# A change to a kernel

A Trainium2 kernel in Tile. Each change is traced through the code before it is run; then its result is given, and at the end why.

## The inputs

From the reference program:

~~~python
D_MODEL = 1024
BATCH = 1
SEQ = 256
DEPTH = 2
HEAD_DIM = 64
BLOCK = 128
NORM_EPS = 1e-6
FOX_HEADS = 4
FORGET_BIAS_MEAN = 2.0
SWA_Q_HEADS = 4
SWA_KV_HEADS = 2
SWA_GROUP = SWA_Q_HEADS // SWA_KV_HEADS
SWA_WINDOW = 128
MLA_HEADS = 4
MLA_Q_LORA = 256
MLA_KV_LORA = 128
MLA_NOPE_DIM = 64
MLA_ROPE_DIM = 32
MLA_V_DIM = 64
ROPE_THETA = 10000.0
DIL_HEADS = 4
DIL_PATTERNS = ((128, 1), (512, 4), (2048, 16))
MIX_WIDTH = (FOX_HEADS + SWA_Q_HEADS + DIL_HEADS) * HEAD_DIM + MLA_HEADS * MLA_V_DIM
IN_SIZES = (
    FOX_HEADS * HEAD_DIM, FOX_HEADS * HEAD_DIM, FOX_HEADS * HEAD_DIM, FOX_HEADS,
    SWA_Q_HEADS * HEAD_DIM, SWA_KV_HEADS * HEAD_DIM, SWA_KV_HEADS * HEAD_DIM,
    MLA_Q_LORA, MLA_KV_LORA, MLA_ROPE_DIM,
    DIL_HEADS * HEAD_DIM, DIL_HEADS * HEAD_DIM, DIL_HEADS * HEAD_DIM,
)
N_IN = sum(IN_SIZES)
FFN_DIM = 3584
N_EXPERTS = 8
TOP_K = 2
N_DENSE = (DEPTH + 1) // 2
N_MOE = DEPTH // 2
_drawn_inputs = setup_inputs
def setup_inputs(seed: int = 0) -> dict:
    key = jax.random.key(seed)
    ks = jax.random.split(key, 24)
    f32 = jnp.float32
    def nrm(k, shape, fan_in):
        return jax.random.normal(k, shape, f32) * fan_in ** -0.5
    def gain(k, shape):
        return 1.0 + 0.02 * jax.random.normal(k, shape, f32)
    x = jax.random.normal(ks[0], (BATCH, SEQ, D_MODEL), f32)
    start = jax.random.randint(ks[1], (BATCH, 1), 0, 1024, dtype=jnp.int32)
    positions = start + jnp.arange(SEQ, dtype=jnp.int32)[None, :]
    return {
        "x": x,
        "positions": positions,
        "attn_norm": gain(ks[2], (DEPTH, D_MODEL)),
        "w_in": nrm(ks[3], (DEPTH, D_MODEL, N_IN), D_MODEL),
        "b_forget": FORGET_BIAS_MEAN + 0.1 * jax.random.normal(ks[4], (DEPTH, FOX_HEADS), f32),
        "mla_q_norm": gain(ks[5], (DEPTH, MLA_Q_LORA)),
        "w_q_up": nrm(ks[6], (DEPTH, MLA_Q_LORA, MLA_HEADS * (MLA_NOPE_DIM + MLA_ROPE_DIM)), MLA_Q_LORA),
        "mla_kv_norm": gain(ks[7], (DEPTH, MLA_KV_LORA)),
        "w_kv_up": nrm(ks[8], (DEPTH, MLA_KV_LORA, MLA_HEADS * (MLA_NOPE_DIM + MLA_V_DIM)), MLA_KV_LORA),
        "sinks": 0.5 * jax.random.normal(ks[9], (DEPTH, SWA_Q_HEADS), f32),
        "w_out": nrm(ks[10], (DEPTH, MIX_WIDTH, D_MODEL), MIX_WIDTH),
        "ffn_norm": gain(ks[11], (DEPTH, D_MODEL)),
        "dense_w_gate": nrm(ks[12], (N_DENSE, D_MODEL, FFN_DIM), D_MODEL),
        "dense_w_up": nrm(ks[13], (N_DENSE, D_MODEL, FFN_DIM), D_MODEL),
        "dense_w_down": nrm(ks[14], (N_DENSE, FFN_DIM, D_MODEL), FFN_DIM),
        "router": nrm(ks[15], (N_MOE, D_MODEL, N_EXPERTS), D_MODEL),
        "moe_w_gate": nrm(ks[16], (N_MOE, N_EXPERTS, D_MODEL, FFN_DIM), D_MODEL),
        "moe_w_up": nrm(ks[17], (N_MOE, N_EXPERTS, D_MODEL, FFN_DIM), D_MODEL),
        "moe_w_down": nrm(ks[18], (N_MOE, N_EXPERTS, FFN_DIM, D_MODEL), FFN_DIM),
        "final_norm": gain(ks[19], (D_MODEL,)),
    }
def setup_inputs(seed=0):
    import zlib
    import numpy as np
    out = dict(_drawn_inputs(seed))
    spreads = {}
    factors = {'mla_q_norm': 8.0, 'mla_kv_norm': 4.32, 'final_norm': 2.839}
    for name, (base, spread) in spreads.items():
        noise = np.random.default_rng([zlib.crc32(name.encode()), seed]).standard_normal(out[name].shape)
        drawn = base * np.exp(spread * noise) if base else spread * noise
        out[name] = jnp.asarray(drawn.astype(out[name].dtype))
    for name, factor in factors.items():
        out[name] = (out[name] * factor).astype(out[name].dtype)
    return out
~~~

## The kernel

This version passes the check below. Parts that the changes do not touch are left out, as marked.

~~~python
import math
from collections import deque
from contextlib import ExitStack
import numpy as np
import concourse.bass as bass
import concourse.tile as tile
from concourse import mybir
from concourse._compat import with_exitstack
F32 = mybir.dt.float32
F16 = mybir.dt.float16
BF16 = mybir.dt.bfloat16
I32 = mybir.dt.int32
U32 = mybir.dt.uint32
AF = mybir.ActivationFunctionType
OP = mybir.AluOpType
PSUM = bass.MemoryType.PSUM
P = 128
D = 1024
S = 256
NT = 2
KD = 8
DEPTH = 2
HD = 64
F = 3584
FC = 512
NCH = F // FC
NE = 8
EPS = 1e-6
N_IN = 2468
BIG = 1e30
SW = 512.0
SH = 16.0
# ... lines 33 to 38 stand in the diff
    d = (t[:, None] + P - np.arange(S)[None, :]).astype(np.float64)
    bias = np.zeros((P, 9, S))
    bias[:, 0] = np.where(d >= 0, 0.0, BIG)
    for i in range(4):
        bias[:, 1 + i] = np.where((d >= 0) & (d <= 127), 2.0 ** -(i + 1) * d, BIG)
        n = (d <= 128) * 1.0 + (d % 4 == 0) + (d % 16 == 0)
        ok = (d >= 0) & (n > 0)
        bias[:, 5 + i] = np.where(ok, 2.0 ** -(i + 5) * d - np.log(np.where(ok, n, 1.0)), BIG)
    ident = np.eye(P)
    tri = t[:, None] <= t[None, :]
    before = t[:, None] < t[None, :]
    iota = np.broadcast_to(t[None, :] + 1, (P, P))
    half = 16
    invf = np.float32(10000.0) ** (-np.arange(half, dtype=np.float32) / np.float32(half))
    c = np.concatenate(
        [ident, np.ones((P, P)), iota, np.broadcast_to(invf[None, :], (P, half)), tri, np.ones((P, P)), before], 1
# ... lines 55 to 57 left out
def hybrid_trunk_kernel(ctx: ExitStack, tc: tile.TileContext, a: dict, out: bass.AP, dbg=None):
    nc = tc.nc
    te, ve, se, ge = nc.tensor, nc.vector, nc.scalar, nc.gpsimd
    cst = ctx.enter_context(tc.tile_pool(name="cst", bufs=1))
    stgp = ctx.enter_context(tc.tile_pool(name="stgp", bufs=N_STG))
    cvtp = ctx.enter_context(tc.tile_pool(name="cvtp", bufs=N_CVT))
    com = ctx.enter_context(tc.tile_pool(name="com", bufs=1))
    ext = ctx.enter_context(tc.tile_pool(name="ext", bufs=1))
# ... lines 66 to 72 stand in the diff
        turn[kind] += 1
# ... lines 74 to 96 stand in the diff
    for layer in range(DEPTH):
# ... lines 98 to 115 stand in the diff
            self.loaded = self.split = self.low = self.used = 0
            self.stage, self.place, self.high, self.ready = {}, {}, {}, {}
            self.held = self.later = False
            self.last = []
            self.ahead = self.most = ahead
            self.brisk = 0
# ... lines 122 to 128 stand in the diff
                self.stage[u] = stg
                self.loaded += 1
            elif place is None and self.last:
                self.last.pop()()
        def high_part(self, u, c):
            se.activation(self.high[u][:, c], self.stage[u][:, c], AF.Copy, scale=SW)
        def low_part(self, u, lo, c):
            ve.scalar_tensor_tensor(lo[:, c], self.stage[u][:, c], SW, self.high[u][:, c], op0=OP.mult, op1=OP.subtract)
        def split_next(self):
# ... lines 138 to 143 stand in the diff
            if u >= len(self.units) - self.brisk:
                self.low_until(u)
                lo = self.part_tiles[1](u)
                for c in (slice(0, m // 2), slice(m // 2, m)):
                    self.high_part(u, c)
                    self.low_part(u, lo, c)
                self.low_done(lo)
            else:
# ... lines 152 to 170 stand in the diff
            self.load_next(self.place.pop(u))
        def get(self, later=0):
            while self.split <= self.used + later:
                self.split_next()
# ... lines 175 to 182 stand in the diff
                self.ahead = min(self.ahead + 1, self.most)
            self.go()
        def go(self):
            while not self.held and self.split < min(len(self.units), self.used + self.ahead):
                self.split_next()
            if self.split == len(self.units):
                self.low_until(self.split)
        def hold(self, on):
            self.held = on
            if on:
                self.low_until(self.split)
            else:
                self.go()
    parts = (
        lambda u: cvtp.tile([P, 2080], F16, tag="hi", name=f"hi{u}"),
        lambda u: cvtp.tile([P, 2080], F16, tag="lo", name=f"lo{u}"),
    )
    def stage_tile(u, place):
        if place:
            return (ext if place[0] == "e" else com).tile([P, 2048], F32, tag=place, name=f"stg{u}")
        return stgp.tile([P, 2080], F32, tag="stg", name=f"stg{u}")
    stream = [Stream(units, stage_tile, parts, N_CVT - 1)]
    stream[0].ahead = 3
    stream[0].brisk = 9
    def unit():
        return stream[0].get()
    def unit_done():
        stream[0].done()
    def hold(on):
        stream[0].hold(on)
    def spread(ap, n):
        return bass.AP(tensor=ap.tensor, offset=ap.offset, ap=[[0, P], [1, n]])
    def early_tile(layer):
        return ext.tile([P, 2048], F32, tag="e0", name=f"early_{layer}")
# ... lines 217 to 226 left out
        src = a["w_kv_up"][layer].rearrange("p (h c) -> p h c", h=4)
# ... lines 228 to 230 left out
    first = ctx.enter_context(ExitStack())
# ... lines 232 to 234 left out
    mid0 = ext.tile([P, 2048], F32, tag="e1", name="mid_0")
    gT = cst.tile([P, 4, KD], F32, name="gT")
    pos_i = cst.tile([P, NT], I32, name="pos_i")
    warm = com.tile([P, 2, KD, S], F16, tag="xn", name="warm")[:, 0, 0:2, :]
# ... lines 239 to 250 left out
        for _ in range(n):
            te.matmul(ps, z, w, start=True, stop=True)
    keep_warm(8, wps, warm[:, 0, :P], warm)
    for _ in range(4):
# ... lines 255 to 261 left out
    for _ in range(3):
        stream[0].load_next()
    bias = ext.tile([P, 9, S], F32, tag="e3", name="bias")
# ... lines 265 to 268 left out
    for _ in range(N_STG - 8):
        stream[0].load_next()
    with nc.allow_non_contiguous_dma("small vectors"):
        for i, src in ((1, a["ffn_norm"][0]), (2, a["attn_norm"][1]), (3, a["ffn_norm"][1])):
# ... lines 273 to 276 left out
    ident = cm[:, 0:P]
    ones, iota1 = cm[:, P : 2 * P], cm[:, 2 * P : 3 * P]
    cm16 = cst.tile([P, 4 * P], F16, name="cm16")
    ident16, tri16, before16, ones16 = cm16[:, 0:P], cm16[:, P : 3 * P], cm16[:, 3 * P : 4 * P], cm16[:, 2 * P : 3 * P]
# ... lines 281 to 284 left out
        se.activation(y, y, AF.Exp, scale=-0.5)
        ve.tensor_tensor(z, y, y, op=OP.mult)
        ve.scalar_tensor_tensor(z, z, -0.5, v, op0=OP.mult, op1=OP.mult)
        ve.scalar_tensor_tensor(y, z, 1.5, y, op0=OP.add, op1=OP.mult)
        return y
    def square_sums(name, both_on_act=False):
        ss = com.tile([P, NT], F32, tag="ss", name=f"ss_{name}")
        sq = com.tile([P, NT, D], F32, tag="xn", name=f"sq_{name}")
# ... lines 293 to 303 left out
            both = com.tile([P, 2, KD, S], F16, tag="hx", name=f"hx_{name}")
# ... lines 305 to 307 left out
        def turn(self, t, half, whole=True):
# ... lines 309 to 328 left out
        def scale(self, early=0):
# ... lines 330 to 344 left out
            self.xTf = com.tile([P, KD, S], F32, tag="hx", name="xTf")
            self.xg = com.tile([P, NT, D], F32, tag="xn", name="xg")
            self.ss = com.tile([P, 2, NT], F32, tag="ssm", name="ssm")
            self.psl = [bank("acc", f"lg{t}") for t in range(NT)]
        def part(self, t, n):
            c = slice(n * 512, (n + 1) * 512)
            sq = bank("wk", f"sqm{t}{n}")
            se.activation(sq, x[:, t, c], AF.Square, accum_out=self.ss[:, n, t : t + 1])
            ge.tensor_tensor(self.xg[:, t, c], x[:, t, c], self.gain[:, c], op=OP.mult)
# ... lines 354 to 366 left out
    def mm3(ps, L, R, first, last):
        (lh, ll), (rh, rl) = L, R
        te.matmul(ps, lh, rh, start=first, stop=False)
        te.matmul(ps, lh, rl, start=False, stop=False)
        te.matmul(ps, ll, rh, start=False, stop=last)
# ... lines 372 to 380 left out
        ve.tensor_scalar(n, n, magic, None, op0=OP.subtract)
# ... lines 382 to 396 left out
        sc = 96.0**-0.5
# ... lines 398 to 401 left out
    def attention(layer, act, feed, follow):
        def atile(shape, nm, dt=F32):
            return act.tile(shape, dt, tag=nm, name=f"{nm}_{layer}")
        wqn, wqr, wkn, wkv, mg, dgr = ups if layer == 0 else up_weights(layer, early_tile(layer), ge)
        mid = mid0 if layer == 0 else ext.tile([P, 2048], F32, tag="e1", name=f"mid_{layer}")
        late_t = ext.tile([P, 2048], F32, tag="e2", name=f"late_{layer}")
# ... lines 408 to 424 left out
        for kt in MLA_KT:
# ... lines 426 to 458 left out
        def out_T(dst, ps, scale, p=(0, P), q=(0, P)):
# ... lines 460 to 466 left out
        def proj_S(t, n, c0=0):
# ... lines 468 to 555 left out
        e1 = atile([P, NT, 4], "e1")
        ve.scalar_tensor_tensor(e1, z, -1.0, z, op0=OP.mult, op1=OP.min)
        se.activation(e1, e1, AF.Exp)
        se.activation(e1, e1, AF.Ln, bias=1.0)
        lf = atile([P, NT, 4], "lf")
        ve.scalar_tensor_tensor(lf, z, 0.0, e1, op0=OP.min, op1=OP.subtract)
# ... lines 562 to 564 left out
        ge.tensor_tensor(lbl, lfb, lbh, op=OP.subtract)
# ... lines 566 to 574 left out
        mixt = com.tile([P, 2, KD, S], F16, tag="xn", name=f"mix_{layer}")
# ... lines 576 to 623 left out
        live = {}
# ... lines 625 to 678 left out
        def pv(i):
# ... lines 680 to 686 left out
            for t in range(NT):
                for j in range(t + 1):
                    c0 = (t + j) * P
# ... lines 690 to 702 left out
        def turn_out(g):
            o = live.pop(("ot", g)).rearrange("p a d -> p (a d)")
            ps = bank("acc" if g == "C" else "pt", f"ot{layer}{g}")
            for k in range(2):
                for t in range(NT):
                    te.transpose(ps[:, k * S + t * P : k * S + (t + 1) * P], o[:, t * S + k * P : t * S + (k + 1) * P], ident)
            k0 = {"A": 0, "B": 2, "C": 4, "D": 6}[g]
            pv_ = ps.rearrange("p (k s) -> p k s", k=2)
            se.copy(mix[0][:, k0 : k0 + 2, :], pv_)
            ve.tensor_tensor(mix[1][:, k0 : k0 + 2, :], pv_, mix[0][:, k0 : k0 + 2, :], op=OP.subtract)
        NHD = len(heads)
        for i in range(NHD + 3):
            if i < NHD:
# ... lines 716 to 723 stand in the diff
                late["gain"] = act.tile([P, 3, 384], F32, tag="tt", name="gain").rearrange("p a s -> p (a s)")[:, :D]
                ge.dma_start(late["gain"], spread(a["ffn_norm"][layer], D))
            if i == NHD:
                if layer < DEPTH - 1:
                    hold(True)
                else:
                    stream[0].low_until(stream[0].split)
            fills.popleft()()
            if i == 15:
                fills.popleft()()
            if i == 10:
                turn_out("C")
# ... lines 736 to 757 left out
        for n in range(2):
            nxt.part(0, n)
        wo_job("B", 1, (0,))
        nxt.turn(0, 0)
        nxt.turn(0, 1)
        nxt.part(1, 0)
        stream[0].held = True
        wo_job("B", 1, (1,))
        nxt.part(1, 1)
        nxt.turn(1, 0)
# ... lines 768 to 838 stand in the diff
        rb2 = rb[:, None, :].to_broadcast([P, 2, S])
        hTs, sgs = {}, {}
        acc = []
        nxt = None
        def pairs(z):
            return z.rearrange("p (j s) -> p j s", j=2)
        def start():
            feed.turn(1, 1)
        def scale():
            rs = feed.scale()
# ... lines 849 to 857 left out
        def products(ps, begins):
            w = unit()
            for c0, c1 in ((0, P), (P, S)) if begins else ((0, S),):
                for j in range(2):
                    for k in range(KD):
                        L = tuple(z[:, k, j * P : (j + 1) * P] for z in w)
                        R = tuple(z[:, c0:c1] for z in feed.k(k))
# ... lines 865 to 868 left out
        def leave_gate(g, m, ps):
            sg = act.tile([P, 512], F32, tag="sg", name=f"dsg{g}_{m}", bufs=4)
# ... lines 871 to 873 left out
        def leave_up(g, m, ps):
            sg = sgs.pop((g, m))
# ... lines 876 to 883 left out
        def gate_up(g):
            pss = [bank("wk", f"dg{g}_{m}") for m in range(2)]
            for m in range(2):
                products(pss[m], g == 0 and m == 0)
                if g > 0:
                    leave_gate(g, m, pss[m])
            if g == 0:
                spread_scale()
                for m in range(2):
                    leave_gate(g, m, pss[m])
                hold(False)
            for m in range(2):
                ps = bank("wk", f"du{g}_{m}")
                products(ps, False)
                leave_up(g, m, ps)
        def down(g):
            nonlocal nxt
            if not acc:
                acc.extend(bank("acc", f"fd{i}") for i in range(4))
            last = g == NCH - 1
            for half in range(2):
                w = unit()
                hT = hTs.pop((g, half))
                for t in range(NT):
                    for n in range(2):
                        for k in range(2):
                            L = tuple(z[:, k * S + t * P : k * S + (t + 1) * P] for z in hT)
                            R = tuple(z[:, k, n * 512 : (n + 1) * 512] for z in w)
                            mm3(acc[2 * t + n], L, R, g == 0 and half == 0 and k == 0, last and half == 1 and k == 1)
                        if last and half == 1:
                            xs = x[:, t, n * 512 : (n + 1) * 512]
                            ve.scalar_tensor_tensor(xs, acc[2 * t + n], 1.0 / (SW * SH), xs, op0=OP.mult, op1=OP.add)
                            if (t, n) == (1, 0):
                                nxt = follow()
                                nxt.turn(0, 0)
                                nxt.turn(0, 1, False)
                            if (t, n) == (1, 1):
                                nxt.turn_low()
                                nxt.turn(1, 0)
                unit_done()
# ... lines 924 to 932 left out
    def moe(layer, act, feed, follow):
        j = layer // 2
        xgf = feed.xg
        m8 = com.tile([P, NT, 8], F32, name="m8")
        ix = com.tile([P, NT, 8], U32, name="ix")
        def top(t):
            lg = feed.psl[t][:, :NE]
            ve.max(m8[:, t, :], lg)
            ve.max_index(ix[:, t, :], m8[:, t, :], lg)
        feed.turn(1, 1)
        top(0)
# ... lines 944 to 950 stand in the diff
        hh = act.tile([P, NT, D], F16, name="hh_m")
        hl = act.tile([P, NT, D], F16, name="hl_m")
        se.activation(hh[:, 0, :], xgf[:, 0, :], AF.Copy, scale=y[:, 0:1])
        top(1)
        ixf = com.tile([P, NT, 2], F32, name="ixf")
        g2 = com.tile([P, NT, 2], F32, name="g2")
        oh = com.tile([P, NT, 2, NE], F32, name="oh")
        mk16 = com.tile([P, NT, NE], F16, name="mk16")
        share = com.tile([P, 2, NT, NE], F32, name="share")
        pm, cb = share[:, 0], share[:, 1]
        ve.tensor_scalar(ixf, ix[:, :, 0:2], 1.0, None, op0=OP.add)
        ve.tensor_tensor(
            oh, iota1[:, None, None, :NE].to_broadcast([P, NT, 2, NE]), ixf[:, :, :, None].to_broadcast([P, NT, 2, NE]),
            op=OP.is_equal,
        )
        ve.tensor_tensor(mk16, oh[:, :, 0, :], oh[:, :, 1, :], op=OP.add)
# ... lines 967 to 1049 stand in the diff
            ve.tensor_tensor(g2[:, :, 1:2], g2[:, :, 1:2], g2[:, :, 0:1], op=OP.mult)
            ve.tensor_scalar(g2, g2, 1.0 / SH, None, op0=OP.mult)
# ... lines 1052 to 1097 stand in the diff
            nc.sync.dma_start(fin["g"], spread(a["final_norm"], D))
# ... lines 1099 to 1113 stand in the diff
            o = fin["o"]
            ss = act.tile([P, NT], F32, tag="ss_fin", name=f"ss_{tag}")
            ve.tensor_tensor(ss, fin["ss"][:, 0], fin["ss"][:, 1], op=OP.add)
            y = rstd_of(ss, D, tag, NT)
            for t in range(NT):
                for n in range(2):
                    c = slice(n * 512, (n + 1) * 512)
                    if n == 0:
                        se.activation(o[:, t, c], o[:, t, c], AF.Copy, scale=y[:, t : t + 1])
                    else:
                        ve.scalar_tensor_tensor(o[:, t, c], x[:, t, c], y[:, t : t + 1], fin["g"][:, c], op0=OP.mult, op1=OP.mult)
                    nc.sync.dma_start(out[0, t * P : (t + 1) * P, c], o[:, t, c])
        def spill(e):
# ... lines 1127 to 1176 stand in the diff
                leave(n, False)
            close_fin("over")
    def dump(i):
        if dbg is not None:
            for t in range(NT):
# ... lines 1182 to 1184 left out
    for t, half in ((0, 0), (0, 1), (1, 0), (1, 1)):
        feed.turn(t, half)
        if t + half > 0:
# ... lines 1188 to 1194 left out
    for i, (phase, layer) in enumerate(((attention, 0), (dense, 0), (attention, 1), (moe, 1))):
        with first if i == 0 else tc.tile_pool(name=f"ph{i}", bufs=1) as act:
# ... lines 1197 to 1217 left out
~~~

## The check

Each version is built for the chip and then run in the instruction-level simulator with its race detector on. The run must end, and the outputs must be finite and agree with the reference within bounds. A version can fail by a data race, a semaphore race, a deadlock, NaN or inf, wrong values, a read of memory that it has not written, or a refusal by the build. The simulator fills memory that was never written with NaN and refuses most reads of bytes that still belong to an earlier tile. Tile gives a tile its slot at its first write; tiles of one tag take their slots in the order in which the code first writes them, while other ready work may be reordered; a deadlock over slots is found when the kernel is built.

## Change 1, to the kernel above

~~~diff
--- before.py
+++ after.py
@@ -33,6 +33,9 @@
 N_STG = 9
 SX = 64.0
 N_CVT = 6
+C = 96
+FH = F // 2
+NB = FH // P
 FQ, FK, FV, SQ, SK, MC, DQ, DK, DV = 0, 256, 512, 772, 1028, 1284, 1700, 1956, 2212
 def host_constants():
     t = np.arange(P)
@@ -66,7 +69,10 @@
     psum = ctx.enter_context(tc.tile_pool(name="psum", bufs=1, space=PSUM))
     dram = ctx.enter_context(tc.tile_pool(name="dram", bufs=1, space=bass.MemoryType.DRAM))
     ctx.enter_context(tc.manual_schedule())
-    banks = {"wk": [0, 1, 2, 3], "acc": [4, 5, 6, 7], "sc": [0, 1], "pt": [2], "o": [3]}
+    banks = {
+        "wk": [0, 1, 2, 3], "acc": [4, 5, 6, 7], "sc": [0, 1], "pt": [2], "o": [3],
+        "gate": [0, 1, 2], "up": [3, 4, 5], "down": [6, 7], "side": [0, 1, 2],
+    }
     turn = dict.fromkeys(banks, 0)
     def bank(kind, name):
         i = banks[kind][turn[kind] % len(banks[kind])]
@@ -74,23 +80,30 @@
         return psum.tile([P, 512], F32, tag=f"b{i}", name=name)
     def rows(w, r0, kt, c0, n):
         return w[r0 : r0 + kt * P, c0 : c0 + n].rearrange("(k p) n -> p k n", p=P)
-    def ffn_units(sets, by_cols=False, tail=False):
+    def dense_units(wg, wu, wd):
         got = []
-        seq = [(s, c) for s in sets for c in range(NCH)]
+        for c in range(NCH + 1):
+            if c < NCH:
+                for w in (wg, wu):
+                    got += [(rows(w, 0, KD, c * FC + c0, 256), KD, 256, False) for c0 in (0, 256)]
+            if c > 0:
+                got += [(rows(wd, (c - 1) * FC + r0, 2, 0, D), 2, D, False) for r0 in (0, 256)]
+        return got
+    def expert_units(sets, tail=False):
+        got = []
+        seq = [(s, h) for s in sets for h in range(2)]
         for i in range(len(seq) + 1):
             if i < len(seq):
-                (wg, wu, _), c = seq[i]
+                (wg, wu, _), h = seq[i]
                 for w in (wg, wu):
-                    if by_cols:
-                        got += [(rows(w, 0, KD, c * FC + c0, 256), KD, 256) for c0 in (0, 256)]
-                    else:
-                        got += [(rows(w, r0, 4, c * FC, FC), 4, FC) for r0 in (0, 512)]
+                    got += [(rows(w, k * P, 1, h * FH, FH), 1, FH, k == KD - 1) for k in range(KD)]
             if i > 0:
-                (_, _, wd), c = seq[i - 1]
-                if tail and i == len(seq):
-                    got += [(rows(wd, c * FC + r0, kt, c0, 512), kt, 512) for r0, kt, c0 in ((0, 4, 0), (0, 2, 512), (256, 2, 512))]
-                    break
-                got += [(rows(wd, c * FC + r0, 2, 0, D), 2, D) for r0 in (0, 256)]
+                (_, _, wd), h = seq[i - 1]
+                ends = tail and i == len(seq)
+                got += [(rows(wd, h * FH + r * P, 2, 0, D), 2, D, False) for r in range(0, NB - 4 if ends else NB, 2)]
+                if ends:
+                    r0 = h * FH + (NB - 4) * P
+                    got += [(rows(wd, r0 + r * P, kt, c0, 512), kt, 512, False) for r, kt, c0 in ((0, 4, 0), (0, 2, 512), (2, 2, 512))]
         return got
     MLA_KT = (2, 2, 4)
     units = []
@@ -98,18 +111,18 @@
         w = a["w_in"][layer]
         r0 = 0
         for kt in MLA_KT:
-            units.append((rows(w, r0, kt, MC, 416), kt, 416))
+            units.append((rows(w, r0, kt, MC, 416), kt, 416, False))
             r0 += kt * P
         for c0, n in ((FV, 260), (FQ, 256), (FK, 256), (DQ, 256), (DK, 256), (DV, 256), (SQ, 256), (SK, 256)):
-            units.append((rows(w, 0, 8, c0, n), 8, n))
+            units.append((rows(w, 0, 8, c0, n), 8, n, False))
         for r0 in (0, 512, 768, 256):
-            units.append((rows(a["w_out"][layer], r0, 2, 0, D), 2, D))
+            units.append((rows(a["w_out"][layer], r0, 2, 0, D), 2, D, False))
         j = layer // 2
         if layer % 2 == 0:
-            sets = [(a["dense_w_gate"][j], a["dense_w_up"][j], a["dense_w_down"][j])]
+            units += dense_units(a["dense_w_gate"][j], a["dense_w_up"][j], a["dense_w_down"][j])
         else:
             sets = [(a["moe_w_gate"][j, e], a["moe_w_up"][j, e], a["moe_w_down"][j, e]) for e in range(NE)]
-        units += ffn_units(sets, layer % 2 == 0, layer == DEPTH - 1)
+            units += expert_units(sets, layer == DEPTH - 1)
     class Stream:
         def __init__(self, units, stage_tile, part_tiles, ahead):
             self.units, self.stage_tile, self.part_tiles = units, stage_tile, part_tiles
@@ -122,7 +135,7 @@
         def load_next(self, place=None):
             u = self.loaded
             if u < len(self.units):
-                src, kt, n = self.units[u]
+                src, kt, n, _ = self.units[u]
                 stg = self.stage_tile(u, place)
                 self.place[u] = place
                 nc.sync.dma_start(stg[:, : kt * n].rearrange("p (k n) -> p k n", k=kt), src)
@@ -138,6 +151,9 @@
             u = self.split
             if u == len(self.units):
                 return self.low_until(u)
+            if self.units[u][3]:
+                self.split += 1
+                return self.low_until(u)
             m = self.units[u][1] * self.units[u][2]
             self.high[u] = self.part_tiles[0](u)
             self.split += 1
@@ -152,19 +168,23 @@
                 self.high_part(u, slice(0, m))
                 self.low_until(u)
         def top_up(self):
-            if self.split < min(len(self.units), self.used + N_CVT):
+            if self.split < min(len(self.units), self.used + N_CVT) and not self.units[self.split][3]:
                 u = self.split
                 self.high[u] = self.part_tiles[0](u)
                 self.high_part(u, slice(0, self.units[u][1] * self.units[u][2]))
                 self.split += 1
         def low_until(self, end):
             while self.low < end:
+                if self.units[self.low][3]:
+                    self.ready[self.low] = (self.stage[self.low],)
+                    self.low += 1
+                    continue
                 lo = self.part_tiles[1](self.low)
                 self.low_part(self.low, lo, slice(0, self.units[self.low][1] * self.units[self.low][2]))
                 self.low_done(lo)
         def low_done(self, lo):
             u = self.low
-            _, kt, n = self.units[u]
+            _, kt, n, _ = self.units[u]
             self.stage.pop(u)
             self.ready[u] = tuple(z[:, : kt * n].rearrange("p (k n) -> p k n", k=kt) for z in (self.high.pop(u), lo))
             self.low += 1
@@ -175,8 +195,12 @@
             self.low_until(self.used + later + 1)
             return self.ready[self.used + later]
         def done(self):
-            self.ready.pop(self.used)
+            u = self.used
+            self.ready.pop(u)
             self.used += 1
+            if self.units[u][3]:
+                self.stage.pop(u)
+                self.load_next(self.place.pop(u))
             if self.later:
                 return
             if self.used % 2 == 0 and self.used > 5:
@@ -716,8 +740,8 @@
                 qk(i)
             if layer == 0 and i == 2:
                 nc.sync.dma_start(bias[:, 1:], a["c_bias"][:, 1:])
-            if layer == DEPTH - 1 and i in (5, 8, 10, 16):
-                stream[0].load_next({5: "e0", 8: "e1", 10: "e2", 16: "e3"}[i])
+            if layer == DEPTH - 1 and i in (5, 10, 16):
+                stream[0].load_next({5: "e0", 10: "e2", 16: "e3"}[i])
             if i in (6, 14, 18):
                 turn_out({6: "A", 14: "D", 18: "B"}[i])
             if i == NHD + 1 and layer == DEPTH - 1:
@@ -768,71 +792,6 @@
         stream[0].top_up()
         nxt.logits(0)
         return nxt
-    def ffn_stream(n_chunks, lhs, begin_acc, finish, hooks, tag, room, opening=None, closing=None):
-        hTs, sgs = {}, {}
-        def gate_up(g, is_up):
-            ps = bank("wk", f"m{tag}{'u' if is_up else 'g'}{g}")
-            begins = opening and g == 0 and not is_up
-            if begins:
-                opening(ps)
-            for half in range(2):
-                w = unit()
-                for k in () if begins else range(4):
-                    mm3(ps, lhs(g, half * 4 + k), tuple(z[:, k, :] for z in w), half == 0 and k == 0, half == 1 and k == 3)
-                if half == 1:
-                    if not is_up:
-                        sgs[g] = room(FC, "sg", g, bool(tag), F32)
-                        se.activation(sgs[g], ps, AF.Silu, scale=1.0 / SW)
-                    else:
-                        ve.scalar_tensor_tensor(sgs[g], ps, SH / SW, sgs[g], op0=OP.mult, op1=OP.mult)
-                unit_done()
-        def trans(g):
-            sg = sgs.pop(g)
-            ps = bank("wk", f"m{tag}T{g}")
-            for j in range(4):
-                te.transpose(ps[:, j * P : (j + 1) * P], sg[:, j * P : (j + 1) * P], ident)
-            if closing and g == n_chunks - 1:
-                both = room(2 * FC, "sg", g, False)
-                hi, lo = both[:, :FC], both[:, FC:]
-            else:
-                hi, lo = (room(FC, f"hT{c}", g, bool(tag)) for c in "hl")
-            se.copy(hi, ps)
-            ve.tensor_tensor(lo, ps, hi, op=OP.subtract)
-            hTs[g] = (hi, lo)
-        def down(g):
-            acc = begin_acc(g)
-            hT = hTs.pop(g)
-            if closing and g == n_chunks - 1:
-                closing(g, hT, acc)
-                return
-            last = g % NCH == NCH - 1
-            for half in range(2):
-                w = unit()
-                pairs = [(n, k) for n in range(2) for k in range(2)]
-                if closing and g == n_chunks - 2:
-                    pairs.sort(key=lambda z: z[1])
-                for n, k in pairs:
-                    kk = half * 2 + k
-                    L = tuple(z[:, kk * P : (kk + 1) * P] for z in hT)
-                    R = tuple(z[:, k, n * 512 : (n + 1) * 512] for z in w)
-                    mm3(acc[n], L, R, g % NCH == 0 and kk == 0, last and kk == 3)
-                    if last and kk == 3:
-                        finish(g, n, acc[n])
-                if closing and half == 0 and g == n_chunks - 2:
-                    trans(g + 1)
-                unit_done()
-        for g in range(n_chunks + 1):
-            if g < n_chunks and not (tag and g > 0):
-                gate_up(g, False)
-            if g > 0 and not (closing and g == n_chunks):
-                trans(g - 1)
-            if tag and 0 < g < n_chunks:
-                gate_up(g, False)
-            if g < n_chunks:
-                gate_up(g, True)
-            if g > 0:
-                down(g - 1)
-            hooks(g)
     def dense(layer, act, feed, follow):
         dg = act.tile([P, NT, P], F32, name="dg_d")
         rb = act.tile([P, S], F32, name="rb_d")
@@ -944,7 +903,6 @@
         pw = bank("acc", "warm_m")
         keep_warm(3, pw, ident16, cm16)
         feed.logits(1)
-        stream[0].load_next("hx")
         ss = com.tile([P, NT], F32, tag="ss", name="ss_m")
         ve.tensor_tensor(ss, feed.ss[:, 0], feed.ss[:, 1], op=OP.add)
         y = rstd_of(ss, D, "m", NT)
@@ -967,83 +925,71 @@
         ve.tensor_scalar(hh[:, 1, :], xgf[:, 1, :], y[:, 1:2], None, op0=OP.mult)
         for t in range(NT):
             se.activation(xgf[:, t, :], xgf[:, t, :], AF.Copy, scale=y[:, t : t + 1])
-            ge.tensor_tensor(hl[:, t, :], xgf[:, t, :], hh[:, t, :], op=OP.subtract)
         keep_warm(4, pw, ident16, cm16)
         psp = bank("acc", "pos")
         for t in range(NT):
             te.matmul(psp[:, t * NE : (t + 1) * NE], before16, mk16[:, t, :], start=True, stop=t == 0)
         te.matmul(psp[:, NE : 2 * NE], ones16, mk16[:, 0, :], start=False, stop=True)
         ve.scalar_tensor_tensor(pm, psp[:, : 2 * NE].rearrange("p (t e) -> p t e", t=NT), 1.0, mk16, op0=OP.add, op1=OP.mult)
-        xg, pTs = {}, {}
-        spare = {}
-        def room(n, nm, e, own, dt=F16):
-            if own:
-                if nm not in spare:
-                    pool, tag = (stgp, "stg") if dt is F32 else (cvtp, ("hi", "lo")[len(spare) % 2])
-                    spare[nm] = pool.tile([P, 2080], dt, tag=tag, name=f"{nm}_own")
-                return spare[nm][:, :n]
-            tag = {"xgh": f"rh{e % 2}", "xgl": f"rl{e % 2}", "yh": f"rh{e % 2}", "yl": f"rl{e % 2}"}.get(nm, nm)
-            return act.tile([P, n], dt, tag=tag, name=f"{nm}{e}", bufs=2 if nm in ("sg", "peT") else 1)
-        def gather(e, parts, pos=None):
-            own = pos is not None
-            if "p" in parts:
-                pe = room(S, "pe", e, own).rearrange("p (t n) -> p t n", t=NT)
+        rest = ext.tile([P, 3, NB * C], F16, tag="e1", name="rest")
+        rest1 = act.tile([P, NB * C], F16, name="rest1")
+        hTs = ((rest[:, 0], rest[:, 1]), (rest[:, 2], rest1))
+        back = com.tile([P, 2048], F32, tag="hx", name="back")
+        yT = back[:, : KD * C]
+        ys = tuple(back[:, 768 + i * 512 : 768 + (i + 1) * 512].bitcast(F16) for i in range(2))
+        sg = act.tile([P, NB * C], F32, name="sg")
+        xg, pes, pTs = {}, {}, {}
+        def slots(e, pos=None):
+            pe = back[:, 2048 - NT * C // 2 :].bitcast(F16).rearrange("p (t s) -> p t s", t=NT)
+            for t in range(NT):
+                pcol = pm[:, t, e : e + 1] if pos is None else pos[:, t : t + 1]
+                ve.tensor_scalar(pe[:, t, :], iota1[:, :C], pcol, None, op0=OP.is_equal)
+            pes[e] = pe
+            xg[e] = tuple(act.tile([P, KD, C], F16, tag=f"xg{c}{e % 2}", name=f"xg{c}{e}") for c in "hl") + (
+                act.tile([P, C], F32, tag=f"xr{e % 2}", name=f"xr{e}"),
+            )
+        def gather(e, i, half):
+            src, dst, pe = (hh, hl)[i], xg[e][i], pes[e]
+            ps = bank("side", f"gx{e}_{i}{half}")
+            for q in range(4):
+                d = half * 4 + q
                 for t in range(NT):
-                    pcol = pm[:, t, e : e + 1] if pos is None else pos[:, t : t + 1]
-                    ve.tensor_scalar(pe[:, t, :], iota1, pcol, None, op0=OP.is_equal)
-                xg[e] = pe
-            if 0 in parts:
-                xh, xl = (room(D, f"xg{c}", e, own).rearrange("p (k n) -> p k n", k=KD) for c in "hl")
-                xg[e] = (xh, xl, xg[e])
-            for i, src in ((0, hh), (1, hl)):
-                if i not in parts:
-                    continue
-                dst, pe = xg[e][i], xg[e][2]
-                for half in range(2):
-                    ps = bank("wk", f"gx{e}_{i}{half}")
-                    for q in range(4):
-                        d = half * 4 + q
-                        for t in range(NT):
-                            te.matmul(ps[:, q * P : (q + 1) * P], src[:, t, d * P : (d + 1) * P], pe[:, t, :], start=t == 0, stop=t == 1)
-                    dd = dst[:, half * 4 : half * 4 + 4, :]
-                    if half == 0:
-                        se.copy(dd, ps.rearrange("p (q s) -> p q s", q=4))
-                    else:
-                        ve.tensor_copy(dd, ps.rearrange("p (q s) -> p q s", q=4))
-            if 1 in parts:
-                ps = bank("wk", f"pet{e}")
+                    te.matmul(ps[:, q * C : (q + 1) * C], src[:, t, d * P : (d + 1) * P], pe[:, t, :], start=t == 0, stop=t == 1)
+            dd, pq = dst[:, half * 4 : half * 4 + 4, :], ps[:, : 4 * C].rearrange("p (q s) -> p q s", q=4)
+            if i == 0:
+                se.copy(dd, pq)
+            else:
+                ve.tensor_copy(dd, pq)
+        def gather_last(e):
+            pe = pes.pop(e)
+            ps = bank("side", f"gr{e}")
+            for i, src in enumerate((hh, hl)):
                 for t in range(NT):
-                    te.matmul(ps[:, t * P : (t + 1) * P], pe[:, t, :], ident16, start=True, stop=True)
-                pTs[e] = room(S, "peT", e, own)
-                se.copy(pTs[e], ps[:, :S])
+                    te.matmul(ps[:, :C], src[:, t, (KD - 1) * P :], pe[:, t, :], start=i + t == 0, stop=i + t == 2)
+            for t in range(NT):
+                te.matmul(ps[:C, P + t * P : P + (t + 1) * P], pe[:, t, :], ident16, start=True, stop=True)
+            se.activation(xg[e][2], ps[:, :C], AF.Copy, scale=SW)
+            pTs[e] = act.tile([P, S], F16, tag=f"peT{e % 3}", name=f"peT{e}")
+            se.copy(pTs[e][:C], ps[:C, P : P + S])
+        def gathers(e):
+            return [lambda i=i, half=half: gather(e, i, half) for i in range(2) for half in range(2)] + [lambda: gather_last(e)]
         keep_warm(2, pw, ident16, cm16)
-        gather(0, ("p",))
+        slots(0)
+        for t in range(NT):
+            ve.tensor_tensor(hl[:, t, :], xgf[:, t, :], hh[:, t, :], op=OP.subtract)
         ve.tensor_tensor(g2[:, :, 1], m8[:, :, 1], m8[:, :, 0], op=OP.subtract)
         ve.tensor_tensor(g2[:, :, 1], g2[:, :, 1], y, op=OP.mult)
         se.activation(g2[:, :, 1], g2[:, :, 1], AF.Exp)
-        stream[0].low_until(stream[0].split)
-        gather(0, (0,))
+        for job in gathers(0):
+            job()
         stream[0].top_up()
         se.preload_act_table_set("silu_and_others")
         stream[0].low_until(stream[0].split)
         stream[0].load_next("xn")
         stream[0].ahead = stream[0].most = N_CVT
+        hold(False)
         over = dram.tile([P, 2, NT, NE], F32, name="over")
         most_i = act.tile([1, 1], I32, name="most_i")
-        def opening(ps):
-            ws = [stream[0].get(i) for i in range(2)]
-            for part in range(2):
-                if part == 1:
-                    gather(0, (1,))
-                    stream[0].low_until(stream[0].split)
-                for half in range(2):
-                    for k in range(4):
-                        L = xg[0][part][:, half * 4 + k, :]
-                        for z in ws[half][: 2 - part]:
-                            te.matmul(ps, L, z[:, k, :], start=part + half + k == 0 and z is ws[0][0], stop=part == 1 and half == 1 and k == 3)
-            shares()
-            turn["wk"] += 1
-            hold(False)
         def shares():
             ve.tensor_scalar(g2[:, :, 0:1], g2[:, :, 1:2], 1.0, None, op0=OP.add)
             ve.reciprocal(g2[:, :, 0:1], g2[:, :, 0:1])
@@ -1052,46 +998,92 @@
             ve.tensor_tensor(oh, oh, g2[:, :, :, None].to_broadcast([P, NT, 2, NE]), op=OP.mult)
             ve.tensor_tensor(cb, oh[:, :, 0, :], oh[:, :, 1, :], op=OP.add)
         def count():
-            ps = bank("wk", "cnt")
+            ps = bank("side", "cnt")
             for t in range(NT):
                 te.matmul(ps[:1, :NE], ones16[:, 0:1], mk16[:, t, :], start=t == 0, stop=t == 1)
             most = act.tile([1, 1], F32, name="most")
             ve.tensor_reduce(most, ps[:1, :NE], axis=mybir.AxisListType.X, op=OP.max)
             ve.tensor_copy(most_i, most)
             ge.dma_start(over, share)
-        accs, ys = {}, {}
-        def begin(g):
-            e = g // NCH
-            if e not in accs:
-                accs[e] = [bank("acc", f"ey{e}_{i}") for i in range(2)]
-            return accs[e]
-        def finish(g, n, ps):
-            e = g // NCH
-            if n == 0:
-                ys[e] = tuple(room(D, f"y{c}", e, e == NE) for c in "hl")
-            yh, yl = ys[e]
+        PER = 512 // C
+        spans = [(b * PER, min(NB, (b + 1) * PER)) for b in range(-(-NB // PER))]
+        def into(ps, k, e):
+            w = unit()
+            xh, xl, xr = xg[e]
+            ends = k == KD - 1
+            if len(w) == 1:
+                for j in range(NB):
+                    b, c = divmod(j, PER)
+                    te.matmul(ps[b][:, c * C : (c + 1) * C], w[0][:, j * P : (j + 1) * P], xr, start=False, stop=ends)
+            else:
+                hi, lo = (z[:, 0, :] for z in w)
+                for j in range(NB):
+                    b, c = divmod(j, PER)
+                    dst, L = ps[b][:, c * C : (c + 1) * C], hi[:, j * P : (j + 1) * P]
+                    te.matmul(dst, L, xh[:, k, :], start=k == 0 and c == 0, stop=False)
+                    te.matmul(dst, L, xl[:, k, :], start=False, stop=False)
+                for j in range(NB):
+                    b, c = divmod(j, PER)
+                    te.matmul(ps[b][:, c * C : (c + 1) * C], lo[:, j * P : (j + 1) * P], xh[:, k, :], start=False, stop=ends)
+            unit_done()
+        def gate_up(i, e, tag, side):
+            ps = [bank("gate", f"m{tag}g{i}_{b}") for b in range(len(spans))]
+            for k in range(KD):
+                into(ps, k, e)
+            for b, (j0, j1) in enumerate(spans):
+                se.activation(sg[:, j0 * C : j1 * C], ps[b][:, : (j1 - j0) * C], AF.Silu, scale=1.0 / SW)
+            ps = [bank("up", f"m{tag}u{i}_{b}") for b in range(len(spans))]
+            for k in range(KD):
+                into(ps, k, e)
+                if k > 4 and side:
+                    side.popleft()()
+            hi, lo = hTs[i % 2]
+            for b, (j0, j1) in enumerate(spans):
+                c = slice(j0 * C, j1 * C)
+                ve.scalar_tensor_tensor(sg[:, c], ps[b][:, : (j1 - j0) * C], SH / SW, sg[:, c], op0=OP.mult, op1=OP.mult)
+                se.copy(hi[:, c], sg[:, c])
+                ve.tensor_tensor(lo[:, c], sg[:, c], hi[:, c], op=OP.subtract)
+        def back_by(acc, i, r, w, k, ds):
+            L = tuple(z[:, r * C : (r + 1) * C] for z in hTs[i % 2])
+            first, ends = i % 2 == 0 and r == 0, i % 2 == 1 and r == NB - 1
+            for part in range(2):
+                for q, d in enumerate(ds):
+                    dst = acc[d // 4][:, d % 4 * C : (d % 4 + 1) * C]
+                    W = w[part][:, k, q * P : (q + 1) * P]
+                    te.matmul(dst, W, L[0], start=first and part == 0 and d % 4 == 0, stop=ends and part == 1)
+                    if part == 0:
+                        te.matmul(dst, W, L[1], start=False, stop=False)
+        accs = {}
+        def down(i, tag, side):
+            if i % 2 == 0:
+                accs[i // 2] = [bank("down", f"m{tag}y{i}_{n}") for n in range(2)]
+            for r in range(0, NB, 2):
+                w = unit()
+                for k in range(2):
+                    back_by(accs[i // 2], i, r + k, w, k, range(KD))
+                unit_done()
+                if side:
+                    side.popleft()()
+        def finish(acc, n):
+            se.activation(yT[:, n * 4 * C : (n + 1) * 4 * C], acc[n][:, : 4 * C], AF.Copy, scale=1.0 / SW)
+        def turn_back(tag, n):
+            ps = bank("side", f"yt{tag}{n}")
+            for q in range(4):
+                te.transpose(ps[:C, q * P : (q + 1) * P], yT[:, (4 * n + q) * C : (4 * n + q + 1) * C], ident)
             c = slice(n * 512, (n + 1) * 512)
-            se.activation(yh[:, c], ps, AF.Copy, scale=1.0 / SW)
-            ve.scalar_tensor_tensor(yl[:, c], ps, 1.0 / SW, yh[:, c], op0=OP.mult, op1=OP.subtract)
+            se.copy(ys[0][:C, c], ps[:C])
+            ve.tensor_tensor(ys[1][:C, c], ps[:C], ys[0][:C, c], op=OP.subtract)
         def scatter(e, t, n, comb=None):
             ccol = cb[:, t, e : e + 1] if comb is None else comb[:, t : t + 1]
-            ps = bank("wk", f"st{e}_{t}{n}")
+            ps = bank("side", f"st{e}_{t}{n}")
             for i in range(2):
-                te.matmul(ps, pTs[e][:, t * P : (t + 1) * P], ys[e][i][:, n * 512 : (n + 1) * 512], start=i == 0, stop=i == 1)
+                te.matmul(ps, pTs[e][:C, t * P : (t + 1) * P], ys[i][:C, n * 512 : (n + 1) * 512], start=i == 0, stop=i == 1)
             xs = x[:, t, n * 512 : (n + 1) * 512]
             ve.scalar_tensor_tensor(xs, ps, ccol, xs, op0=OP.mult, op1=OP.add)
-        def hooks(g):
-            e, c = divmod(g, NCH)
-            if g == 0:
-                count()
-            if g >= 44:
-                stream[0].most = max(stream[0].most - 1, 3)
-                stream[0].ahead = stream[0].most
-            if c in (1, 2) and e > 0:
-                for n in range(2):
-                    scatter(e - 1, c - 1, n)
-            if c in (2, 3, 4) and e + 1 < NE:
-                gather(e + 1, ({2: "p", 3: 0, 4: 1}[c],))
+        def returns(e, comb=None):
+            return [lambda n=n: turn_back(e, n) for n in range(2)] + [
+                lambda t=t, n=n: scatter(e, t, n, comb) for t in range(NT) for n in range(2)
+            ]
         fin = {}
         def final_gain():
             fin["g"] = stgp.tile([P, 2080], F32, tag="stg", name="final_gain")[:, :D]
@@ -1099,15 +1091,14 @@
         stream[0].last.append(final_gain)
         def open_fin(tag):
             fin["o"] = com.tile([P, NT, D], F32, tag="xn", name=f"o_{tag}")
-            fin["sq"] = com.tile([P, NT, D], F32, tag="hx", name=f"sq_{tag}")
             fin["ss"] = act.tile([P, 2, NT], F32, tag="ssf", name=f"ssf_{tag}")
         def leave(n, add=True):
             c = slice(n * 512, (n + 1) * 512)
-            o, sq, ssf = fin["o"], fin["sq"], fin["ss"]
+            o, ssf = fin["o"], fin["ss"]
             for t in range(NT):
                 if add:
                     scatter(NE - 1, t, n)
-                se.activation(sq[:, t, c], x[:, t, c], AF.Square, accum_out=ssf[:, n, t : t + 1])
+                se.activation(bank("up", f"sq{n}{t}{add}"), x[:, t, c], AF.Square, accum_out=ssf[:, n, t : t + 1])
                 if n == 0:
                     ge.tensor_tensor(o[:, t, c], x[:, t, c], fin["g"][:, c], op=OP.mult)
         def close_fin(tag):
@@ -1127,50 +1118,82 @@
             pc = act.tile([P, 2, NT], F32, tag="pc", name="pc")
             with nc.allow_non_contiguous_dma("small vectors"):
                 nc.sync.dma_start(pc, over[:, :, :, bass.ds(e, 1)].rearrange("p i t o -> p i (t o)"))
-            ve.tensor_scalar(pc[:, 0, :], pc[:, 0, :], float(P), None, op0=OP.subtract)
+            ve.tensor_scalar(pc[:, 0, :], pc[:, 0, :], beyond, None, op0=OP.subtract)
             sets = [tuple(a[n][j, bass.ds(e, 1)].rearrange("o k n -> (o k) n") for n in ("moe_w_gate", "moe_w_up", "moe_w_down"))]
-            halves = {}
-            def part(i, u):
-                if i == 0:
-                    halves[u] = com.tile([P, 2, 2048], F16, tag="xn", name=f"vp{u}")
-                return halves[u][:, i]
-            main, stream[0] = stream[0], Stream(
-                ffn_units(sets), lambda u, _: com.tile([P, 2048], F32, tag="hx", name=f"vs{u}"), (lambda u: part(0, u), lambda u: part(1, u)), 0
-            )
+            main, stream[0] = stream[0], Stream(expert_units(sets), stage_tile, parts, 0)
             stream[0].load_next()
             v = NE
-            gather(v, ("p", 0, 1), pc[:, 0, :])
-            ffn_stream(
-                NCH, lambda g, k: (xg[v][0][:, k, :], xg[v][1][:, k, :]), lambda g: begin(g + v * NCH),
-                lambda g, n, ps: finish(g + v * NCH, n, ps), lambda g: None, "v", room,
-            )
-            for t in range(NT):
-                for n in range(2):
-                    scatter(v, t, n, pc[:, 1, :])
+            slots(v, pc[:, 0, :])
+            for job in gathers(v):
+                job()
+            for i in range(3):
+                if i < 2:
+                    gate_up(i, v, "v", None)
+                if i > 0:
+                    down(i - 1, "v", None)
+            for n in range(2):
+                finish(accs[0], n)
+            for job in returns(v, pc[:, 1, :]):
+                job()
             stream[0] = main
-        def closing(g, hT, acc):
+        def closing(i):
             open_fin("main")
-            for i, (n, kks) in enumerate(((0, range(4)), (1, (0, 1)), (1, (2, 3)))):
+            acc = accs[i // 2]
+            for r in range(0, NB - 4, 2):
                 w = unit()
-                for k, kk in enumerate(kks):
-                    L = tuple(z[:, kk * P : (kk + 1) * P] for z in hT)
-                    mm3(acc[n], L, tuple(z[:, k, :] for z in w), False, kk == 3)
+                for k in range(2):
+                    back_by(acc, i, r + k, w, k, range(KD))
                 unit_done()
-                if i == 0:
+            for p, (n, r, kt) in enumerate(((0, NB - 4, 4), (1, NB - 4, 2), (1, NB - 2, 2))):
+                w = unit()
+                for k in range(kt):
+                    back_by(acc, i, r + k, w, k, range(4 * n, 4 * n + 4))
+                unit_done()
+                if p == 0:
                     se.preload_act_table_set("natural_log_exp_and_others")
-                if i != 1:
-                    finish(g, n, acc[n])
+                    finish(acc, 0)
+                if p == 1:
+                    turn_back("e", 0)
+            finish(acc, 1)
             leave(0)
+            turn_back("e", 1)
             leave(1)
-        ffn_stream(
-            NE * NCH, lambda g, k: (xg[g // NCH][0][:, k, :], xg[g // NCH][1][:, k, :]), begin, finish, hooks, "", room, opening, closing
-        )
+        n_half = 2 * NE
+        for i in range(n_half + 1):
+            e = i // 2
+            side = deque()
+            if i == 0:
+                side.append(count)
+            if i % 2 == 0 and e + 1 < NE:
+                side.append(lambda e=e: slots(e + 1))
+                side.extend(gathers(e + 1))
+            if i % 2 == 1 and e > 0:
+                side.extend(returns(e - 1))
+            if i < n_half:
+                gate_up(i, e, "", side)
+            if i == 0:
+                shares()
+            if i == n_half:
+                closing(i - 1)
+            elif i > 0:
+                down(i - 1, "", side)
+                if i % 2 == 0:
+                    for n in range(2):
+                        finish(accs[e - 1], n)
+            else:
+                while side:
+                    side.popleft()()
+            assert not side
         close_fin("main")
         n_most = nc.values_load(most_i, min_val=0, max_val=S)
-        with tc.If(n_most > P):
+        beyond = act.tile([P, 1], F32, name="beyond")
+        with tc.If(n_most > C):
+            ve.memset(beyond, 0.0)
             se.preload_act_table_set("silu_and_others")
-            with tc.For_i(0, NE, 1) as e:
-                spill(e)
+            with tc.For_i(0, 2, 1):
+                ve.tensor_scalar(beyond, beyond, float(C), None, op0=OP.add)
+                with tc.For_i(0, NE, 1) as e:
+                    spill(e)
             se.preload_act_table_set("natural_log_exp_and_others")
             open_fin("over")
             for n in range(2):
~~~

### Trace

1. The diff, hunk by hunk.
   - Constants: `C = 96`, `FH = 1792`, `NB = 14`.
   - Banks: `gate` 0-2, `up` 3-5, `down` 6-7, and `side` 0-2 again, all on tags `b0`..`b7`.
   - Units: dense keeps its order. Experts get one-row-block units of 1792 columns, and the eighth carries a raw flag.
   - Stream: raw units skip `hi`/`lo`, and their stage slot is returned in `done`.
   - Attention: the `e1` load is dropped. `ffn_stream` and the `hx` load are removed.
   - MoE setup: `hl` moves to VectorE, and `rest` (tag `e1`), `rest1`, `back` (tag `hx`), `sg`, `xg`, `xr` and `peT` are new.
   - Jobs: `opening` and `hooks` become `side` queues holding `count`, `slots`, `gathers` and `returns`.
   - End: squares go to `up` banks, and the spill runs two passes with `beyond`.

2. Unit order. `expert_units` gives, for half i, 8 gate units, 8 up units, then 7 down units of half i-1. The driver calls `gate_up(i)` and then `down(i - 1)`: 8 + 8 + 7. The tail has r = 0,2,4,6,8 (five units) and then three; `closing` takes five from `range(0, 10, 2)` and three more. The widths 1792 and 2048 fit `[P, 2048]`. The counts match.

3. Raw units. For unit 7, `split_next` advances `split` and runs `low_until(7)`, with no `hi` tile. `get` then runs `low_until(8)`, which sets `ready[7] = (stage[7],)`. Is its stage tile reused too early? `low_done` never runs for it. `done` pops the stage and calls `load_next` after the matmuls are issued. That load waits on PE work that needs only units up to 7, so no cycle forms. A window of 6 units holds at most 6 `hi` tiles, against `N_CVT = 6`.

4. PSUM in `into`. `PER = 5`, so the spans are (0,5), (5,10), (10,14) and use at most 480 columns. At k=0 the start is set only for c=0. The Trainium skill's PSUM page states that such a matmul clears the written bits of the whole bank, so c=1..4 overwrite. Their `xl` matmuls then add. At k=7, `xr` carries `scale=SW`, which matches weights scaled by 512 in the other units. `stop=ends` is true there.

5. `back_by`. With i even and r=0, d=0 and d=4 start banks 6 and 7, and the others overwrite. The end is i odd, r=13, part 1. The next expert's `down(2)` comes at i=3, after `finish(accs[0])` at i=2. In the tail, `ds` = 4..7 uses q = 0..3 on 512-column units. This closes.

6. Do `side` and `gate` collide on banks 0-2? Side jobs run in the up loop at k = 5, 6, 7 and in `down`, after the `Silu` reads of the gate tiles were issued. Each bank is one tag with `bufs=1`, so the tile's release orders PE behind those reads. The next gate tiles follow every side evacuation in code.

7. Layout of `back`, in fp32 columns: `yT` 0..767, `ys` 768..1279 and 1280..1791, `pe` 1952..2047, which is 192 fp16 = 2 x 96. Nothing overlaps. `xTf` holds `hx` until `feed.logits(1)`, which is issued earlier. `rest` is 3 * 1344 * 2 = 8064 bytes, within the 8192 of `e1`. The `xn` load follows the `hl` reads of `xgf`.

8. Lifetimes. `xg[e+1]` takes parity (e+1)%2, last read at half 2e-1. `peT` has three tags: `returns(e-1)` runs at half 2e+1, while tag (e+1)%3 last served expert e-2, returned at 2e-1. Only `[:C]` of `pTs` is written and read. The odd queue has 6 jobs against 3 + 7 pops, and the even one also has 6. At i=0 there are 7, with 3 popped in `gate_up` and the rest by the `while`. `assert not side` holds.

9. Space in `act`. The new large tiles are 8192 + 2688 + 5376 + 6144 + 768 + 1536 = 24704 bytes. The old ones were 8192 + 2048 + 4096 + 512 + 8192 + 1024 = 24064. The growth of these large tiles is 640 bytes; the total of all pools cannot be formed here.

10. Moved reads: who writes `share` before `count` copies it? `share` is `com.tile([P, 2, NT, NE])`, with `pm` = half 0 and `cb` = half 1. `pm` is written by the `scalar_tensor_tensor` from `psp`. `cb` is written only by the last line of `shares()`: `ve.tensor_tensor(cb, oh[:, :, 0, :], oh[:, :, 1, :], op=OP.add)`. `count` ends with `ge.dma_start(over, share)`, which reads both halves.
    - Before the change, `opening` called `shares()` inside `gate_up(0, False)`, and `hooks(0)` called `count()` after it.
    - Now at i=0, `side.append(count)` makes `count` the first job. `gate_up(0, 0, "", side)` pops it at k=5 of the up loop. Only after `gate_up` returns does `if i == 0: shares()` run.

    So the DMA is traced before any write of `cb`. Does a dependency rescue it? Tile's tracking follows recorded accesses: the DMA depends on the earlier `pm` write, and the later `cb` write becomes a write-after-read that waits for the DMA. The tracking thus fixes the wrong order. No memset or other write of `share[:, 1]` stands in the printed moe lines, and its tag is its own. The DMA reads 16 fp32 values per partition (64 bytes) that were never written. The read is unconditional, outside the `tc.If`.

11. Could it be harmless? `over` is consumed only in `spill`, so when no expert exceeds 96 tokens the main result does not use it. The scatters at i=3 use `cb` itself, written by then. The unwritten read still happens in every run, and the check names such a read as a failure. If the spill ran, `pc[:, 1, :]` would come from those unwritten bytes, not from `cb`.

12. Spill. Positions 1..256 less 96 and then 192 cover all three ranges, and a masked 0 becomes negative and never matches. The spill stream has `ahead` 0 and loads each next unit at `low_done` or `done`. `beyond` is memset before the loops. Nothing else fails here.

13. `leave` writes squares to `up` banks with only the accumulator read. Those banks are free after the last up multiply, and ScalarE may write fp32 to PSUM. This closes.

14. Weighing. Bank sharing, raw units, slots and flags all close. The one fault is certain on every schedule: `ge.dma_start(over, share)` now precedes `shares()` and reads the `cb` half unwritten. No data race arises, because the later write is ordered behind the DMA. The forecast is a read of never-written memory at that DMA. The remaining doubt is whether a plain copy of such bytes is reported when its consumer is skipped.

Verdict before the run: it reads memory that it has not written, or goes out of bounds (chance of passing: 17 in 100).

### Result

The version deadlocked.

~~~text
DeadlockException: Deadlock detected!
Tile stg0_23376 (needed by I-23348, BassTileLoopBlock from kernel.py::1193) is waiting for a slot of tag 'stg' of pool 'stgp' (bufs=9); only 1 of that tag's slots is held (by final_gain_22484), but this control-flow block can't start until as many are free as its body uses.
If the tiles on a line above must be live at the same time, raise bufs= for their tag or give some of them another tag.
  line 1237, in kernel: with tile.TileContext(nc) as tc:
~~~

## Trying a fix

No step found the slot fault; step 12 cleared the spill. The message says that the loop block, which needs `stg0_23376`, waits for tag `stg` of pool `stgp`. Of its 9 slots only one is held, by `final_gain_22484`, but the block starts only when as many are free as its body uses. The body's new stream, `Stream(expert_units(sets), stage_tile, parts, 0)`, stages all 46 units with place `None`, so in `stgp`, and rotates through all 9. `fin["g"]` is read by `leave` after the loops, so 8 are free. That line set it off; the old stream staged in `hx`. A repair needs a slot that nothing holds across the loops. `back` holds `hx`; `xn` is free between `o_main` and `o_over`. Separately, step 10's order is real: `count` copies `cb` before `shares` writes it. That is mended too.

~~~diff
--- before.py
+++ after.py
@@ -1121,5 +1121,7 @@
             ve.tensor_scalar(pc[:, 0, :], pc[:, 0, :], beyond, None, op0=OP.subtract)
             sets = [tuple(a[n][j, bass.ds(e, 1)].rearrange("o k n -> (o k) n") for n in ("moe_w_gate", "moe_w_up", "moe_w_down"))]
-            main, stream[0] = stream[0], Stream(expert_units(sets), stage_tile, parts, 0)
+            main, stream[0] = stream[0], Stream(
+                expert_units(sets), lambda u, _: com.tile([P, 2048], F32, tag="xn", name=f"vs{u}"), parts, 0
+            )
             stream[0].load_next()
             v = NE
@@ -1164,5 +1166,5 @@
             side = deque()
             if i == 0:
-                side.append(count)
+                side.extend((shares, count))
             if i % 2 == 0 and e + 1 < NE:
                 side.append(lambda e=e: slots(e + 1))
@@ -1172,6 +1174,4 @@
             if i < n_half:
                 gate_up(i, e, "", side)
-            if i == 0:
-                shares()
             if i == n_half:
                 closing(i - 1)
~~~

The loop body no longer takes a `stg` slot, so `final_gain` may stay. With `ahead` 0 one stage tile lives at a time: the next load follows the low part, or `done` for a raw unit, so one `xn` slot of 8192 bytes serves. The first queue has 8 jobs: 3 popped in `gate_up`, 5 by the `while`, and `cb` is written before the DMA. The risk is another tag held across the loops, or a fault in the numbers that the build had hidden. Chance of passing: 77 in 100.

The patched version stopped with an error in the simulator.

~~~text
RuntimeError: I-5394: start=False matmul into mg0_0_5064 outside an open accumulation group in that PSUM bank (none started, already stopped, or the data belongs to another group): missing start=True?
~~~

### A second try, on top of the first

The build's deadlock is gone, and a fault that it hid now shows. The message says that I-5394 is a `start=False` matmul into `mg0_0_5064` with no group open in that bank. `mg0_0` is the first gate bank, five column blocks of 96. Units k = 0 to 6 issue 14 * 3 matmuls each, 294 in all; if tiles and instructions share one count, a gap of 330 likely puts I-5394 early in k = 7, far past the start flags of k = 0. There `stop=ends` is true for every j: j = 0 closes the bank's only group, and j = 1 finds none open. `back_by` repeats the slip, stopping at each d of r = 13. The repair is to stop once per bank, at its last block: c = 4 or j = 13 in `into`, d = 3 and d = 7 in `back_by`. New starts would discard partial sums.

~~~diff
--- before.py
+++ after.py
@@ -1015,5 +1015,6 @@
                 for j in range(NB):
                     b, c = divmod(j, PER)
-                    te.matmul(ps[b][:, c * C : (c + 1) * C], w[0][:, j * P : (j + 1) * P], xr, start=False, stop=ends)
+                    bank_ends = ends and (c == PER - 1 or j == NB - 1)
+                    te.matmul(ps[b][:, c * C : (c + 1) * C], w[0][:, j * P : (j + 1) * P], xr, start=False, stop=bank_ends)
             else:
                 hi, lo = (z[:, 0, :] for z in w)
@@ -1051,5 +1052,5 @@
                     dst = acc[d // 4][:, d % 4 * C : (d % 4 + 1) * C]
                     W = w[part][:, k, q * P : (q + 1) * P]
-                    te.matmul(dst, W, L[0], start=first and part == 0 and d % 4 == 0, stop=ends and part == 1)
+                    te.matmul(dst, W, L[0], start=first and part == 0 and d % 4 == 0, stop=ends and part == 1 and d % 4 == 3)
                     if part == 0:
                         te.matmul(dst, W, L[1], start=False, stop=False)
~~~

Each gate and up bank now has one start, at k = 0, and one stop, at j = 4, 9 or 13 of the raw unit. Each down bank starts at its first block and stops at d = 3 or 7; in the tail `ds` still ends there. The side banks start and finish each block before the next, so they hold. No tile or count changes. What remains is a fault further on in the run, such as the values or the spill. Chance of passing: 80 in 100.

The patched version passed the check.

The pass confirms that a separate tag for the spill's staging clears the build and that one stop per bank clears the simulator; the patched version was not run on a chip. Both faults are cured for the check. The two stop edits were tested only together, and the earlier `shares` never alone. A spill load can no longer overlap the reads of the previous stage tile, because `xn` has one slot.

## Why change 1 failed

Slots: by the message's rule, a control-flow block needs its whole body's slots free at once, not just those live at one moment, and under `manual_schedule`, which keeps the written order, a holder that is read after the block cannot yield. `fin["g"]` is such a holder. Before the change only the `sg` room took a `stg` slot in the loop, which fits beside it.

Accumulation groups: by the simulator's message, a `start=False` matmul needs an open group in its PSUM bank. For outputs on the same partitions a group is the bank's, not a column block's, so a stop on one block ends it for its neighbours. Before the change each gate, up and down accumulator of the experts was a single output of 512 columns in its own bank, so its last matmul was also the bank's last. The Trainium skill's PSUM page says that the stop flag has no observable effect on trn2, so the stop edits serve the check; the start flags, which do act there, were right already.

On a chip. The build stops while the instructions are being ordered, so no program exists and nothing reaches a chip.

The trace in hindsight. Step 12 went wrong. It noted that the spill stream "has `ahead` 0 and loads each next unit at `low_done` or `done`" and closed with "Nothing else fails here". It never asked which tag `stage_tile` uses or who holds a slot of it across the loop. The printed `final_gain`, `N_STG = 9`, the removed `com.tile(... tag="hx" ...)` lambda and the `fin["g"]` reads after the loop show the conflict.

Steps 4 and 5 followed the start flags across the blocks of a bank but not the stops. Step 4 noted that "`stop=ends` is true there" without asking what the first such stop leaves open for the next block, and step 5 ended with "This closes".

Step 14 then said that "slots and flags all close", which is false for both, and called the read in step 10 "the one fault", although the slot deadlock stops the build before any read happens. Step 10's order is correct as code: `count` issued `ge.dma_start(over, share)` before `shares()` wrote `cb`. Its effect was never run, since the first patch mended that order too; in the patched version `shares` comes first.

The sums in steps 2, 8 and 9 recount correctly.

To carry over. When a change moves a loop body's tiles onto a tag whose slots are also used outside, list every tile of that tag that is read after the loop. Subtract those that are written before the loop from `bufs` and compare the rest with the slots the whole body rotates through, not with the tiles live at one moment. When several outputs share a PSUM bank on the same partitions while they accumulate, check the stops as well as the starts: one start at the bank's first matmul, one stop at its last.
